# A change to a kernel

A Trainium2 kernel in raw Bass. Each change is traced through the code before it is run; then its result is given, and at the end why.

## The inputs

From the reference program:

~~~python
D_MODEL = 1024
BATCH = 1
SEQ = 512
DEPTH = 1
CHUNK = 64
POOL_WIDTH = 1024
POOL_WINDOWS = (2, 4, 8, 16)
POOL_GROUPS = len(POOL_WINDOWS)
POOL_GROUP_WIDTH = POOL_WIDTH // POOL_GROUPS
HGRN_WIDTH = 1024
HGRN_EXPAND = 128
HGRN_HEADS = HGRN_WIDTH // HGRN_EXPAND
HGRN_HEAD_V = HGRN_WIDTH // HGRN_HEADS
MIX_WIDTH = POOL_WIDTH + HGRN_WIDTH
IN_WIDTH = 2 * POOL_WIDTH + 4 * HGRN_WIDTH
EPS = 1e-6
N_BRANCH = 4
BRANCH_WIDTH = 512
Q_BLOCK = 128
GM_GROUPS = 4
GM_CHUNK = 128
GM_GROUP_DIM = BRANCH_WIDTH // GM_GROUPS
DSA_HEADS = 4
DSA_HEAD_DIM = BRANCH_WIDTH // DSA_HEADS
DSA_LATENT = 128
IDX_HEADS = 4
IDX_DIM = 64
TOPK_MAX = 256
CONV_WIDTH = 3
FOX_HEADS = 4
FOX_HEAD_DIM = BRANCH_WIDTH // FOX_HEADS
W = BRANCH_WIDTH
IN_SPLITS = (
    W, W, W,
    W, DSA_LATENT, IDX_HEADS * IDX_DIM, IDX_DIM, IDX_HEADS, W,
    W, W, W, W,
    W, W, W, FOX_HEADS, W,
    N_BRANCH * D_MODEL,
)
IN_WIDTH_2 = sum(IN_SPLITS)
_drawn_inputs = setup_inputs
def setup_inputs(seed=0):
    out = dict(first_inputs(seed))
    for name, value in second_inputs(seed + 1).items():
        if name != "x":
            out[name + "_2"] = value
    return out
def setup_inputs(seed=0):
    import zlib
    import numpy as np
    out = dict(_drawn_inputs(seed))
    spreads = {}
    factors = {'ada_b': 4.162,
     'pool_scale': 5.148,
     'hgrn_norm_w': 4.024,
     'norm_post_w': 3.37,
     'gm_ln_g_2': 21.889,
     'gm_ln_b_2': 51.127,
     'gm_b_s_2': 10.353,
     'dsa_kv_g_2': 8.0,
     'fox_b_f_2': 29.96}
    for name, (base, spread) in spreads.items():
        noise = np.random.default_rng([zlib.crc32(name.encode()), seed]).standard_normal(out[name].shape)
        drawn = base * np.exp(spread * noise) if base else spread * noise
        out[name] = __import__('jax').numpy.asarray(drawn.astype(out[name].dtype))
    for name, factor in factors.items():
        out[name] = (out[name] * factor).astype(out[name].dtype)
    return out
~~~

## The kernel

This version passes the check below. Parts that the changes do not touch are left out, as marked.

~~~python
import numpy as np
import concourse.bass as bass
from concourse import mybir
from contextlib import ExitStack
P = 128
S = 512
TT = S // P
D = 1024
KT = D // P
HEADS = 8
C = 64
NC = S // C
EPS = 1e-6
U = 1024
RING = 5
SPLITS = 4
AHEAD = SPLITS - 1
NEG = -1.0e30
# ... lines 19 to 25 stand in the diff
ORDER += [("q", j) for j in range(6)]
for g in range(4):
    ORDER += [("u", 2 * g), ("u", 2 * g + 1), ("gp", 2 * g), ("gp", 2 * g + 1),
              ("gate_ada", 2 * g), ("gate_ada", 2 * g + 1)]
    ORDER += {0: [("q", 6)], 1: [("f", 7)], 2: [("q", 7)], 3: [("i", j) for j in range(4)]}[g] + [("pw", g)]
ORDER += [("i", j) for j in range(4, 8)] + [("gh", j) for j in range(8)]
ORDER += [("wo", j) for j in range(16)]
# ... lines 33 to 38 left out
for j in range(KT):
    ORDER += [("ga", 4 * j), ("ga", 4 * j + 1), ("br", 2 * j), ("ga", 4 * j + 2), ("ga", 4 * j + 3), ("br", 2 * j + 1)]
ORDER += [("w2", j) for j in range(8)]
ADA = ("ada", "gate_ada")
FETCH += ORDER[KT:]
UNIT = {u: n for n, u in enumerate(ORDER)}
FIRST_PAIR, LAST_PAIR = 2, 2 * KT - 1
# ... lines 46 to 51 left out
HALF = S // 2
T_STEP = {step: i + 1 for i, step in enumerate([(1, "full"), (2, "full"), (1, "lo"), (2, "lo"), (3, "full"), (4, "full"),
                                               (4, "lo"), (3, "lo")])}
M_SPLIT_AT = {("sa", LAST_PAIR): 0, ("sb", LAST_PAIR): 1, ("sc", LAST_PAIR): 2, ("w2", 0): 3}
def raw_done(u):
    if u[0] == "ga" and u[1] >= 2 * FIRST_PAIR:
        return STEP["sc" if u[1] % 2 else "sd", u[1] // 2]
    return STEP[u]
# ... lines 60 to 68 stand in the diff
def wo_pair(j):
    return j if j < 8 else (j + 4) % 8
def ada_count(kind, j):
    return 16 * (kind == "gate_ada") + j + 1
GATES = ("gp", "gh", "az", "bz", "cz", "dz")
PANELS = ("f", "q", "u", "gp", "gh", "bq", "au", "az", "bz", "cc", "cx", "cb", "cz", "dq", "dk", "dz", "ga")
PAIRS = ("pw", "br")
# ... lines 76 to 80 left out
for _kind, _j in USED:
# ... lines 82 to 87 left out
    if _kind == "fk" and _j:
        continue
    for _i in range(TT if _kind in TOKEN_UNITS or _kind == "fk" else 2 if _kind in PAIRS else 1):
# ... lines 91 to 93 left out
def to_split(k):
    if k < KT - 1:
        return [k + 1]
    return [KT, KT + 1, KT + 2] if k == KT - 1 else [k + AHEAD] if k + AHEAD < len(USED) else []
# ... lines 98 to 151 left out
for _name, _n in (("c", 8), ("ada_b", 16), ("pre_w", 8), ("pool_scale", 8), ("lb", 8), ("nw", 1),
                  ("conv_w", 12)):
    PAR[_name] = slice(_at, _at + _n)
    _at += _n
NPAR = _at
def program(nc, dram, out):
    f32, f32r, bf16, i32 = mybir.dt.float32, mybir.dt.float32r, mybir.dt.bfloat16, mybir.dt.int32
    ALU, ACT, AX = mybir.AluOpType, mybir.ActivationFunctionType, mybir.AxisListType
    with ExitStack() as ctx:
# ... lines 161 to 183 left out
        R_HT = take(32768)
        R_B, R_K, R_Q, R_V, R_MP = (take(16384) for _ in range(5))
# ... lines 186 to 195 left out
        def cols(n):
# ... lines 197 to 208 left out
        hT_full = at("hT_full", R_Q, [P, KT, S])
        hT_hi = at("hT_hi", R_HT, [P, KT, S], f32r)
        hT_lo = at("hT_lo", R_HT + 16384, [P, KT, S], f32r)
# ... lines 212 to 305 left out
        acc = [ctx.enter_context(nc.psum_tensor(f"acc{n}", [P, S], f32)) for n in range(4)]
        side = [ctx.enter_context(nc.psum_tensor(f"side{n}", [P, S], f32)) for n in range(4)]
        def sem(name):
            return ctx.enter_context(nc.semaphore(name))
# ... lines 310 to 314 left out
        hi_made, lo_made = sem("hi_made"), sem("lo_made")
# ... lines 316 to 321 left out
        x_rstd, xT_made, xT_copied = sem("x_rstd"), sem("xT_made"), sem("xT_copied")
        mod_summed, h_full, h_hi, h_lo = sem("mod_summed"), sem("h_full"), sem("h_hi"), sem("h_lo")
        x_squared, x0_made, x7_made = sem("x_squared"), sem("x0_made"), sem("x7_made")
# ... lines 325 to 343 left out
        tiles_made, f_heads_made = sem("tiles_made"), sem("f_heads_made")
# ... lines 345 to 373 left out
        def wait_tile(eng, end, t):
            if t < TT - 1:
                eng.wait_ge(tiles_made, (TT - 1) * GROUP_ENDS.index(end) + t + 1)
            else:
                eng.wait_ge(unit_used, STEP[end] + 1)
        def split_at(k):
            if USED[k] == ("bs", 0):
                return first_hi[:, :], first_lo[:, :]
            return w_hi[:, k % SPLITS, :], w_lo[:, k % SPLITS, :]
# ... lines 383 to 397 left out
        def banks_of(p):
            return side if p % 2 == 0 else acc
# ... lines 400 to 407 left out
        def _(sp):
            for kind, j in FETCH:
                if kind == "x":
                    sp.dma_start(x_in[:, j, :], dram["x"][j * P:(j + 1) * P, :]).then_inc(x_here[j], 16)
                    continue
                if kind == "ada":
# ... lines 414 to 421 stand in the diff
                if n >= RING:
                    last = ORDER[n - RING]
                    if last[0] == "gate_ada":
                        sp.wait_ge(ada_summed, ada_count(*last))
                    else:
                        sp.wait_ge(lo_made, raw_done(last) + 1)
# ... lines 428 to 432 left out
                sp.dma_start(raw[:, n % RING, 0:width], src).then_inc(raw_in[n % RING], 16)
            out_tiles = out.rearrange("(t p) d -> p t d", p=P)
            for t in range(TT):
                sp.wait_ge(left_made, t + 1)
                sp.wait_ge(out_made, t + 1)
                sp.dma_start(out_tiles[:, t, :], x2[t]).then_inc(stored, 16)
            sp.wait_ge(stored, 16 * TT)
        @block.gpsimd
        def _(pool):
# ... lines 442 to 463 left out
            pool.wait_ge(h_lo, KT)
# ... lines 465 to 473 left out
            pool.wait_ge(ms_made, HEADS)
# ... lines 475 to 496 left out
            for half in (slice(0, S), slice(S, D)):
# ... lines 498 to 502 left out
        def _(act):
# ... lines 504 to 508 left out
            def split_hi(k):
# ... lines 510 to 521 left out
                nc.scalar.activation(split_at(k)[0][:, 0:WIDTH.get(kind, U)], strip_of(k), ACT.Copy).then_inc(hi_made, 1)
# ... lines 523 to 525 left out
            nc.scalar.activation(tmp8, par[:, PAR["c"]], ACT.Exp, scale=-1.0).then_inc(c_exp, 1)
# ... lines 527 to 529 left out
            def rstd_of_x(t):
                then(nc.scalar.activation(rstd[:, t:t + 1], ss[:, t:t + 1], ACT.Ln, scale=1.0 / D, bias=EPS))
                then(nc.scalar.activation(rstd[:, t:t + 1], rstd[:, t:t + 1], ACT.Exp, scale=-0.5))
                nc.scalar.activation(turn_x[:, t, :], ident[:, :], ACT.Copy, scale=rstd[:, t:t + 1]).then_inc(x_rstd, 1)
            act.wait_ge(consts, 2)
            square_x(0)
            rstd_of_x(0)
            act.wait_ge(x_squared, 1)
            rstd_of_x(1)
            for t in (2, 3):
                square_x(t)
                rstd_of_x(t)
            def copy_xT(kt):
# ... lines 543 to 554 stand in the diff
                nc.scalar.activation(hT_full[:, kt, :], src, ACT.Identity, scale=scale, bias=shift).then_inc(h_full, 1)
            def weigh_strips(kt):
                j = 2 * kt
                act.wait_ge(ada_in[j % ADA_RING], 16 * (j // ADA_RING + 1))
                act.wait_ge(mod_summed, kt - 1)
                for strip in BY_ACT[kt]:
                    nc.scalar.activation(ada_acc[:, kt % 2, strip, :], ada_tile(j)[:, strip * 256:(strip + 1) * 256],
                                         ACT.Copy, scale=silu_c[:, strip:strip + 1]).then_inc(strip_weighed, 1)
            split_hi(0)
            modulate_h(0)
            for kt in XT_COPIES:
# ... lines 566 to 568 left out
            def copy_out(dst, result, by, **more):
                nc.scalar.activation(dst, acc[result % 4][:, :], ACT.Copy, **more).then_inc(by, 1)
            def enter_second_block():
                def square_y(t):
                    wait_tile(act, ("wo", 15), t)
                    nc.scalar.activation(y_squares[:, :], acc[(RESULT["wo", 1] + t) % 4][:, :], ACT.Square,
                                         accum_out=ss_y[:, 4 + t:5 + t]).then_inc(y_squared, 1)
                def rstd_of_y(t):
                    act.wait_ge(y_squared, t + 1)
                    then(nc.scalar.activation(rstd_y[:, t:t + 1], ss_y[:, 4 + t:5 + t], ACT.Ln, scale=1.0 / D,
                                              bias=ss_y[:, 8 + t:9 + t]))
                    nc.scalar.activation(rstd_y[:, t:t + 1], rstd_y[:, t:t + 1], ACT.Exp, scale=-0.5).then_inc(y_rstd, 1)
                def rstd_of_x2(t):
                    act.wait_ge(x2_made, t + 1)
                    then(nc.scalar.activation(x2_squares[:, :], x2[t], ACT.Square, accum_out=ss_h[:, t:t + 1]))
                    then(nc.scalar.activation(rstd_h[:, t:t + 1], ss_h[:, t:t + 1], ACT.Ln, scale=1.0 / D, bias=EPS))
                    nc.scalar.activation(rstd_h[:, t:t + 1], rstd_h[:, t:t + 1], ACT.Exp, scale=-0.5).then_inc(x2_rstd, 1)
                def upper_h2(t):
                    for n in (2 * t, 2 * t + 1):
                        act.wait_ge(x2T_made, n + 1)
                        half = n % 2
                        nc.scalar.activation(hT_hi[:, 4 * half:4 * half + 4, t * P:(t + 1) * P],
                                             side[n % 4][:, :].rearrange("p (k s) -> p k s", s=P), ACT.Copy)\
# ... lines 592 to 612 left out
            def side_slot(slot):
                for s in TURN_AT.get(slot, []):
                    n, w = BANK2.index(("turn", s)), (s // 4 % TT + 1) * P
# ... lines 616 to 618 left out
                    nc.scalar.activation(probsT[:, s % 2, 0:w], side[2][:, 0:w], ACT.Copy).then_inc(bank2_read, 1)
                for s in SUM_AT.get(slot, []):
                    if s % 4 == 3:
                        q = s // 4
                        act.wait_ge(summed, s + 1)
                        if s < SPARSE:
                            if q:
                                act.wait_ge(turned, BANK2.index(("up", q - 1)) + 1)
                            nc.scalar.activation(lat_out[:, :], side[3][:, :], ACT.Copy).then_inc(bank3_read, 1)
                        else:
                            tok = slice((q % TT) * P, (q % TT + 1) * P)
                            nc.scalar.activation(y_raw["d"][:, :, tok], side[3][:, :].rearrange("p (h s) -> p h s", s=P),
                                                 ACT.Copy).then_inc(bank3_read, 1)
                if slot in UP_AT:
                    q = UP_AT[slot]
                    n = BANK2.index(("up", q))
                    act.wait_ge(turned, n + 1)
                    nc.scalar.activation(y_raw["b"][:, :, q * P:(q + 1) * P],
                                         side[2][:, :].rearrange("p (h s) -> p h s", s=P), ACT.Copy).then_inc(bank2_read, 1)
                for s in SCORES_AT.get(slot, []):
                    w = (s // 4 % TT + 1) * P
                    act.wait_ge(max_made, s + 1)
                    if s >= 2:
                        act.wait_ge(turned, BANK2.index(("turn", s - 2)) + 1)
                    nc.scalar.activation(probs[:, s % 2, 0:w], side[s % 2][:, 0:w], ACT.Exp, bias=top_neg[:, s:s + 1],
                                         accum_out=row_sum[:, s:s + 1]).then_inc(exp_made, 1)
            def gate_sigmoid(n):
                act.wait_ge(silu_bound, n + 1)
                then(nc.scalar.activation(gate_e(n), gate_e(n), ACT.Ln))
                nc.scalar.activation(gate_e(n), gate_e(n), ACT.Exp, scale=-1.0).then_inc(silu_sig, 1)
            def upper_parts(kind, j, n):
                done_head = n - 2 if n else -1
                if done_head >= 0:
                    act.wait_ge(o_final, done_head + 1)
                    nc.scalar.activation(mixh_hi[done_head], o_sb[:, :], ACT.Copy).then_inc(mixh_hi_made, 1)
                if kind == "gh":
                    act.wait_ge(kT_made, j + 1)
                    wait_freed(act, RESULT["pw", 3] + 1)
                    nc.scalar.activation(mixp_hi[:, j, :], mix_pool[:, j, :], ACT.Copy).then_inc(mixp_hi_made, 1)
            def rstd_of_head(n):
                act.wait_ge(ms_made, n + 1)
                then(nc.scalar.activation(o_sq[:, :], side[3][:, :], ACT.Ln, scale=1.0 / P, bias=EPS))
                nc.scalar.activation(o_sq[:, :], o_sq[:, :], ACT.Exp, scale=-0.5).then_inc(o_rstd, 1)
            def copy_keys(n):
                act.wait_ge(kT_made, n + 1)
                nc.scalar.activation(k_decT[:, :, :], side[0][:, 0:S - P].rearrange("p (t k) -> p t k", t=TT - 1), ACT.Copy)\
# ... lines 665 to 667 left out
            def spread_near(pair):
# ... lines 669 to 671 left out
                for b in range(P // B):
                    nc.scalar.activation(blocks(attn[pair], b, b), near[pair][b * B:(b + 1) * B, :, :], ACT.Copy)
            def copy_outer(m):
                act.wait_ge(scores_made, m + 1)
                pair, l = m // NL, m % NL
                if l == NS:
                    ps = side[LEVEL_BANKS[m][0] % 4]
                    for b in (0, 2):
                        ins = nc.scalar.activation(blocks(attn[pair], b, b + 1),
                                                   ps[b * B:(b + 1) * B, :].rearrange("p (n s) -> p n s", s=B), ACT.Copy)
                    ins.then_inc(outer_copied, 1)
                else:
                    for i, use in enumerate(LEVEL_BANKS[m]):
                        nc.scalar.activation(
                            attn[pair][0:C, 2 * i:2 * i + 2, :].rearrange("p h (t o s) -> p (h t) o s", o=2, s=C)[:, :, 1, :],
                            side[use % 4][0:C, :].rearrange("p (n s) -> p n s", s=C), ACT.Copy).then_inc(outer_copied, 1)
            gates = 0
            finals = [0]
            before = None
# ... lines 691 to 701 stand in the diff
                if before in GATES and (kind, j) != ("wo", 0):
                    gate_sigmoid(gates - 1)
                before = kind
                g = DIFF_AT.get((kind, j))
                if g is not None:
                    act.wait_ge(d_made, g + 1)
                    if g:
                        act.wait_ge(unit_used, STEP["pw", g - 1] + 1)
                    nc.scalar.activation(d_hi[:, :, :], sums[(g + 1) % 2][:, :, 0:S], ACT.Copy).then_inc(d_hi_made, 1)
                for h in GATES_AT.get((kind, j), []):
                    act.wait_ge(f_bound, h + 1)
                    then(nc.scalar.activation(forget_g[:, h, :], forget_g[:, h, :], ACT.Ln))
                    nc.scalar.activation(forget_g[:, h, :], forget_g[:, h, :], ACT.Exp, scale=-1.0).then_inc(f_sig, 1)
# ... lines 715 to 721 left out
                if n in range(HEADS):
                    copy_keys(n)
                upper_parts(kind, j, n)
                if (kind, j) not in EARLIER and (kind, j) not in GROUP_ENDS and k >= KT and kind not in ("sa", "br"):
                    act.wait_ge(unit_used, k + 1)
                if (kind, j) == ("fk", KT - 1):
                    for h in range(HEADS - 1):
                        if h < HEADS - 2:
                            act.wait_ge(f_heads_made, h + 1)
                        else:
                            act.wait_ge(unit_used, k + 1)
                        nc.scalar.activation(forget_g[:, h, :], (acc + side)[h][:, :], ACT.Exp, scale=-1.0)\
                            .then_inc(freed["act"] if h < 4 else side_f_read, 1)
                if kind == "f":
                    nc.scalar.activation(forget_g[:, j, :], acc[RESULT[kind, j] % 4][:, :], ACT.Exp, scale=-1.0)\
                        .then_inc(freed["act"], 1)
                if kind == "q":
                    nc.scalar.activation(queries[:, j, :], acc[RESULT[kind, j] % 4][:, :], ACT.Copy)\
                        .then_inc(freed["act"], 1)
                if kind == "u":
                    if j >= 2:
                        act.wait_ge(d_lo_made, j // 2)
                    nc.scalar.activation(u_pad[:, j % 2, 16:], acc[RESULT[kind, j] % 4][:, :], ACT.Copy)\
                        .then_inc(freed["act"], 1)
                if kind in GATES:
                    if gates:
                        wait_freed(act, RESULT[GATE_ORDER[gates - 1]])
                    nc.scalar.activation(gate_e(gates), acc[RESULT[kind, j] % 4][:, :], ACT.Exp, scale=-1.0)\
# ... lines 750 to 753 left out
                if (kind, j % 4) == ("i", 3):
                    act.wait_ge(d_lo_made, 4)
                    for t in range(TT):
                        r = RESULT["i", j // 4] + t
                        wait_tile(act, (kind, j), t)
                        nc.scalar.activation(values[:, t, (j // 4) * S:(j // 4 + 1) * S], acc[r % 4][:, :], ACT.Copy)\
                            .then_inc(freed["act"], 1)
                if n in range(1, HEADS + 1):
# ... lines 762 to 765 left out
                    nc.scalar.activation(o_sb[:, :], side[3][:, :], ACT.Copy).then_inc(o_squared, 1)
                if (kind, j) == ("wo", 7):
                    for t in range(TT):
                        r = RESULT["wo", 0] + t
                        wait_tile(act, (kind, j), t)
                        nc.scalar.activation(y_left[:, t, :], acc[r % 4][:, :], ACT.Copy).then_inc(freed["act"], 1)
# ... lines 772 to 778 left out
                if (kind, j) == ("bs", 3):
                    for t in range(TT):
                        wait_tile(act, (kind, j), t)
                        nc.scalar.activation(side_tok[:, t, :], acc[(RESULT["bs", 0] + t) % 4][:, 0:SIDE], ACT.Copy)\
# ... lines 783 to 787 left out
                    then(nc.scalar.activation(rstd_kv, ss_kv, ACT.Ln, scale=1.0 / P, bias=EPS))
                    nc.scalar.activation(rstd_kv, rstd_kv, ACT.Exp, scale=-0.5).then_inc(lat_rstd, 1)
                if kind == "bq":
                    copy_out(lat_q[:, j, :], r, freed["act"])
                    if j == 0:
                        act.wait_ge(idxT_made, 1)
                        for n, dst in enumerate((latT[:, :], idx_qT[:, 0, :], idx_qT[:, 1, :], idx_kT[:, :])):
                            nc.scalar.activation(dst, side[n][:, :], ACT.Copy).then_inc(idxT_copied, 1)
# ... lines 796 to 809 left out
                if (kind, j) == ("av", 3):
# ... lines 811 to 816 left out
                    nc.scalar.activation(rstd_v, rstd_v, ACT.Exp, scale=-0.5).then_inc(bn_rstd, 1)
# ... lines 818 to 831 left out
                for _ in range(finals_at(k)):
                    act.wait_ge(y_final, finals[0] + 1)
                    name, kt = FINAL[finals[0]]
                    nc.scalar.activation(y_hi[name][:, kt, :], y_tmp[:, :], ACT.Copy).then_inc(y_hi_made, 1)
# ... lines 836 to 838 left out
                if slot == FORGET_AT:
                    act.wait_ge(fgt_abs, 1)
                    then(nc.scalar.activation(forget[:, 1, :], forget[:, 1, :], ACT.Exp, scale=-1.0))
                    nc.scalar.activation(forget[:, 1, :], forget[:, 1, :], ACT.Ln, bias=1.0).then_inc(fgt_ln, 1)
                    act.wait_ge(fgt_sum, 1)
                    nc.scalar.activation(forget_r[0:4, :], forget[:, 0, :], ACT.Copy, scale=-1.0).then_inc(fgt_hi, 1)
                if kind == "ga":
                    if j >= 2:
                        wait_freed(act, RESULT["br", (j - 2) // 2] + j % 2)
                    nc.scalar.activation(sig[:, j % 2, :], acc[r % 4][:, :], ACT.Sigmoid).then_inc(freed["act"], 1)
                if (kind, j) in (("dq", 2), ("dq", 3)):
                    n = j - 1
                    act.wait_ge(t_step, T_STEP[n, "full"])
                    nc.scalar.activation(t_hi[n][:, :, :], t_full[n][:, :, :], ACT.Copy).then_inc(t_hi_made, 1)
                if (kind, j) == ("ga", 3):
                    act.wait_ge(t_step, T_STEP[4, "full"])
                    nc.scalar.activation(t_hi[4][:, :, :], t_full[4][:, :, :], ACT.Copy).then_inc(t_hi_made, 1)
                    act.wait_ge(t_step, T_STEP[3, "full"])
                    nc.scalar.activation(quarter(hT_hi, 0, 1), t3_full[:, :, :], ACT.Copy).then_inc(t_hi_made, 1)
                p = j - FIRST_PAIR
                if kind == "sa":
# ... lines 860 to 862 left out
                    else:
                        act.wait_ge(t_step, T_STEP[3, "lo"])
                    nc.scalar.activation(gate_a[:, 0:HALF], banks_of(j)[0][:, 0:HALF], ACT.Copy).then_inc(part_kept, 1)
                if kind == "sb":
                    nc.scalar.activation(gate_a[:, HALF:], banks_of(j)[0][:, 0:HALF], ACT.Copy).then_inc(part_kept, 1)
                if kind == "br" and p >= 0:
                    act.wait_ge(part_made, 3 * p + 3)
                    nc.scalar.activation(gate_b[:, :], banks_of(j)[0][:, 0:HALF], ACT.Copy).then_inc(part_kept, 1)
# ... lines 871 to 892 left out
                if (kind, j) == ("w2", 7):
                    act.wait_ge(left_scaled, 1)
                    for t in range(TT):
# ... lines 896 to 898 left out
                        then(nc.scalar.activation(rstd_o[:, t:t + 1], ss_o[:, 4 + t:5 + t], ACT.Ln, scale=1.0 / D,
                                                  bias=rstd_o[:, 4 + t:5 + t]))
# ... lines 901 to 906 left out
        def _(dve):
# ... lines 908 to 924 left out
            def sum_modulation(kt, part):
                j = 2 * kt + part
                mine = [strip for strip in range(4 * part, 4 * part + 4) if strip not in BY_PE.get(kt, [])]
                for strip in mine:
# ... lines 929 to 937 left out
                    else:
                        if strip == 5:
                            dve.wait_ge(ada_summed, ada_count("ada", 2 * kt))
# ... lines 941 to 952 left out
                if part:
                    dve.wait_ge(ada_summed, ada_count("ada", j))
# ... lines 955 to 958 left out
            def modulate(kt):
                shift, scale = mod[:, kt:kt + 1], mod[:, 8 + kt:9 + kt]
                dve.wait_ge(mod_summed, kt + 1)
# ... lines 962 to 968 left out
            def lower_h(kt):
                dve.wait_ge(h_full, kt + 1)
                dve.wait_ge(h_hi, kt + 1)
                nc.vector.tensor_tensor(out=hT_lo[:, kt, :], in0=hT_full[:, kt, :], in1=hT_hi[:, kt, :].bitcast(f32),
                                        op=ALU.subtract).then_inc(h_lo, 1)
            def split_lo(k):
# ... lines 975 to 984 left out
                dve.wait_ge(hi_made, k + 1)
                hi, lo = split_at(k)
                nc.vector.tensor_tensor(out=lo[:, 0:width], in0=strip_of(k), in1=hi[:, 0:width].bitcast(f32),
                                        op=ALU.subtract).then_inc(lo_made, 1)
            def combine(k):
# ... lines 990 to 1002 left out
                if kind == "sd":
                    dve.wait_ge(combined, 3 * (n - 1) + 1)
                    dve.wait_ge(lo_made, STEP["sa", j] + 1)
# ... lines 1006 to 1011 left out
            def make_tokens(kind, j):
                hi = {(r, c): quarter(hT_hi, r, c).bitcast(f32) for r in (0, 1) for c in (0, 1)}
                lo = {(r, c): quarter(hT_lo, r, c).bitcast(f32) for r in (0, 1) for c in (0, 1)}
# ... lines 1015 to 1018 left out
                if (kind, j) == ("dq", 2):
                    dve.wait_ge(t_step, T_STEP[1, "full"])
                    then(nc.vector.tensor_tensor(out=full[2], in0=hi[1, 1], in1=full[1], op=ALU.subtract))
                    nc.vector.tensor_tensor(out=full[2], in0=full[2], in1=lo[1, 1], op=ALU.add).then_inc(t_step, 1)
# ... lines 1023 to 1030 left out
                if (kind, j) == ("ga", 2):
                    dve.wait_ge(t_step, T_STEP[2, "lo"])
# ... lines 1033 to 1039 left out
                if (kind, j) == ("br", 1):
                    dve.wait_ge(t_step, T_STEP[3, "full"])
                    dve.wait_ge(t_hi_made, 4)
                    nc.vector.tensor_tensor(out=quarter(hT_lo, 0, 1), in0=t3_full[:, :, :],
                                            in1=quarter(hT_hi, 0, 1).bitcast(f32), op=ALU.subtract).then_inc(t_step, 1)
# ... lines 1045 to 1075 left out
            def window_sums(g):
# ... lines 1077 to 1079 left out
                for r in range(g + 1):
                    dst, shift = sums[r % 2], 1 << r
# ... lines 1082 to 1190 left out
            def enter_second_block():
                def make_x2(t):
                    r = RESULT["wo", 1] + t
                    dve.wait_ge(y_rstd, t + 1)
                    then(nc.vector.scalar_tensor_tensor(out=x2[t][:, S:D], in0=acc[r % 4][:, :],
# ... lines 1196 to 1207 left out
                def lower_h2(t):
                    for n in (2 * t, 2 * t + 1):
                        dve.wait_ge(h2_hi_made, n + 1)
                        half = n % 2
                        tiles = (slice(None), slice(4 * half, 4 * half + 4), slice(t * P, (t + 1) * P))
                        nc.vector.tensor_tensor(out=hT_lo[tiles], in0=side[n % 4][:, :].rearrange("p (k s) -> p k s", s=P),
                                                in1=hT_hi[tiles].bitcast(f32), op=ALU.subtract).then_inc(h2_made, 1)
# ... lines 1215 to 1230 left out
            def side_slot(slot):
                for s in SCORES_AT.get(slot, []):
                    w = (s // 4 % TT + 1) * P
                    dve.wait_ge(logits_made, s + 1)
                    col = slice(s, s + 1)
# ... lines 1236 to 1287 left out
            dve.wait_ge(silu_made, 1)
            dve.wait_ge(x_here[1], 16)
            nc.vector.tensor_tensor_reduce(out=squares[:, :], in0=x_in[:, 1, :], in1=x_in[:, 1, :], scale=1.0, scalar=0.0,
                                           op0=ALU.mult, op1=ALU.add, accum_out=ss[:, 1:2]).then_inc(x_squared, 1)
            sum_modulation(0, 0)
            sum_modulation(0, 1)
            modulate(0)
# ... lines 1295 to 1302 stand in the diff
            gates = 0
            finals = [0]
            before = (None, 0)
            for k, (kind, j) in enumerate(USED):
                if k + 1 < KT:
                    modulate(k + 1)
                    if k + 2 < KT:
# ... lines 1310 to 1312 left out
                    lower_h(k + 1)
# ... lines 1314 to 1369 left out
                if (kind, j) == ("fk", KT - 2):
                    make_constants()
                for h in range(HEADS - 1) if (kind, j) == ("fk", KT - 1) else [7] if kind == "f" else []:
                    if h in range(4, 7):
                        dve.wait_ge(side_f_read, h - 3)
                    else:
                        wait_freed(dve, RESULT["f", 7] if h == 7 else RESULT["fk", 0] + h)
# ... lines 1377 to 1385 left out
                if kind == "pw":
                    dve.wait_ge(unit_used, k + 1)
                    wait_freed(dve, RESULT["gp", 2 * j + 1])
                    for o in range(2):
                        r = RESULT["pw", j] + o
                        nc.vector.scalar_tensor_tensor(out=mix_pool[:, 2 * j + o, :], in0=acc[r % 4][:, :],
# ... lines 1392 to 1395 left out
                if n in range(1, HEADS + 1):
                    split_squares(n - 1)
                if n in range(HEADS):
# ... lines 1399 to 1579 left out
        def _(pe):
            def weights(k, first=True):
                if first:
                    pe.wait_ge(lo_made, k + 1)
                return split_at(k)
# ... lines 1585 to 1588 left out
            def product(ps, w, x, first, last):
                nc.tensor.matmul(ps, w[0], x[0], start=first, stop=False)
                nc.tensor.matmul(ps, w[0], x[1], start=False, stop=False)
                return nc.tensor.matmul(ps, w[1], x[0], start=False, stop=last)
            def quarters(ps, w, col, x, first=True, last=True):
                for kt in range(4):
                    cols, out_ = slice(col + kt * P, col + (kt + 1) * P), ps[:, 0:HALF]
# ... lines 1596 to 1602 left out
            def strassen(k, kind, j):
# ... lines 1604 to 1618 left out
                if kind == "sb":
                    w = weights(k)
                    if p == 0:
                        pe.wait_ge(t_step, T_STEP[2, "lo"])
# ... lines 1623 to 1625 left out
                if kind == "br":
                    hi, lo = weights(k)
# ... lines 1628 to 1631 left out
                    for o in range(2):
                        if o == 1:
                            w = weights(k + 1)
                            pe.wait_ge(part_kept, 3 * p + 2)
                            if p == 0:
                                pe.wait_ge(t_step, T_STEP[3, "lo"])
                            quarters(ps[0], w, 0, h[0, 1], first=False).then_inc(part_made, 1)
                        name = "abcd"[2 * (j % 2) + o]
                        for kt in range(4):
                            cols = slice((4 * o + kt) * P, (4 * o + kt + 1) * P)
# ... lines 1642 to 1644 left out
                if kind == "sc":
                    w = weights(k)
                    pe.wait_ge(part_kept, 3 * p + 3)
                    if p == 0:
                        pe.wait_ge(t_step, T_STEP[4, "lo"])
# ... lines 1650 to 1654 left out
            def panel(k, kind, j, early=None, midway=None):
                hi, lo = weights(k)
                ps = bank(RESULT[kind, j])
                for kt in range(KT):
# ... lines 1659 to 1662 left out
                    cols = slice(kt * P, (kt + 1) * P)
# ... lines 1664 to 1666 left out
            def token_units(k, kind, j, source, width, x_ready=None, tile_done=None, early=None):
                per, count = TOKEN_UNITS[kind], TOGETHER.get((kind, j), 1)
                for t in range(TT):
# ... lines 1670 to 1673 left out
                    for i in range(count - 1, -1, -1):
                        hi, lo = weights(k - i, t == 0)
                        first, last = (j - i) % per == 0, (j - i) % per == per - 1
# ... lines 1677 to 1687 left out
                        for a in range(2):
                            x = source(2 * ((j - i) % per) + a)
                            cols = slice(a * width, (a + 1) * width)
# ... lines 1691 to 1754 left out
            def head_output(n):
# ... lines 1756 to 1758 left out
                for t in range(TT):
                    cols = slice(t * P, (t + 1) * P)
# ... lines 1761 to 1763 left out
                for c in range(1, TT):
                    cols = slice(c * P, (c + 1) * P)
# ... lines 1766 to 1795 left out
            def sum_values(s):
                n = BANK2.index(("turn", s))
# ... lines 1798 to 1809 left out
            def logits(s):
# ... lines 1811 to 1813 left out
                tok = slice(q * P, (q + 1) * P)
                if s >= 2:
                    pe.wait_ge(exp_made, s - 1)
                if s < SPARSE:
# ... lines 1818 to 1822 left out
                    bias = sel_of[q] if q else causal16[:, :]
                    ins = nc.tensor.matmul(ps[:, 0:w], ident16[:, :], bias, start=False, stop=True)
# ... lines 1825 to 1834 left out
            def side_slot(slot):
# ... lines 1836 to 1848 left out
                if slot in UP_AT:
                    q = UP_AT[slot]
                    n = BANK2.index(("up", q))
# ... lines 1852 to 1869 left out
            def turn_tile(t, kt):
                return nc.tensor.matmul((acc + side)[kt][:, t * P:(t + 1) * P], x_in[:, t, kt * P:(kt + 1) * P],
                                        turn_x[:, t, :], start=True, stop=True)
            def sum_mod(kt):
                direct, j = BY_PE.get(kt, []), 2 * kt + 1
                if direct:
                    pe.wait_ge(ada_in[j % ADA_RING], 16 * (j // ADA_RING + 1))
                    pe.wait_ge(silu_made, 1)
                if kt:
                    pe.wait_ge(scale_made, kt)
                for o in range(2):
                    ps = side[3][:, 8 * o + kt:8 * o + kt + 1]
                    for strip in direct:
                        at_ = (strip % 4) * 256 + o * P
                        nc.tensor.matmul(ps, ada_tile(j)[:, at_:at_ + P], silu_c[:, strip:strip + 1],
                                         start=(strip == direct[0]), stop=False)
                    pe.wait_ge(mod_ready, kt + 1)
                    ins = nc.tensor.matmul(ps, ada_acc[:, kt % 2, 0, o * P:(o + 1) * P], ones[:, 0:1],
                                           start=not direct, stop=True)
                ins.then_inc(mod_summed, 1)
# ... lines 1890 to 1902 stand in the diff
            ins.then_inc(x7_made, 1)
            for k, (kind, j) in enumerate(USED):
                if (kind, j) in EARLIER:
# ... lines 1906 to 1927 stand in the diff
                          (lambda: transpose_keys(head)) if head in range(HEADS) else None)
                if kind in ("i", "bs", "av", "dv"):
                    token_units(k, kind, j, lambda kt: (hT_hi[:, kt, :], hT_lo[:, kt, :]), SIDE if kind == "bs" else S,
                                x_ready=h2_tile if (kind, j) == ("bs", 2) else None)
                if kind in ("sa", "sb", "sc", "sd") or (kind == "br" and j >= FIRST_PAIR):
                    strassen(k, kind, j)
                elif kind == "br":
                    hi, lo = weights(k)
                    for o in range(2):
                        name = "abcd"[2 * (j % 2) + o]
                        pe.wait_ge(y_made, 1 + FINAL.index((name, 3)))
                        ps = bank(RESULT[kind, j] + o)
                        for kt in range(4):
                            cols = slice((4 * o + kt) * P, (4 * o + kt + 1) * P)
                            ins = product(ps[:, :], (hi[:, cols], lo[:, cols]),
# ... lines 1943 to 1947 left out
                if kind == "pw":
                    pe.wait_ge(d_lo_made, j + 1)
                    hi, lo = weights(k)
                    for o in range(2):
                        ps = bank(RESULT[kind, j] + o)
                        for a in range(2):
                            cols = slice(a * 256 + o * P, a * 256 + (o + 1) * P)
                            ins = product(ps[:, :], (hi[:, cols], lo[:, cols]), (d_hi[:, a, :], d_lo[:, a, :]),
                                          a == 0, a == 1)
                    ins.then_inc(unit_used, 1)
                if kind == "wo":
# ... lines 1959 to 1962 left out
                    def mixed_tile(kt, right=j // 8):
                        kt = 2 * wo_pair(8 * right + kt // 2) + kt % 2
                        return (mixp_hi[:, kt, :], mixp_lo[:, kt, :]) if kt < KT else \
                            (mixh_hi[kt - KT], mixh_lo[:, kt - KT, :])
# ... lines 1967 to 1971 left out
                if head in range(1, HEADS + 1):
                    head_output(head - 1)
                if head in range(HEADS):
# ... lines 1975 to 1987 left out
                if kind == "bq" and j:
                    pe.wait_ge(idxT_copied, 4)
                    w = (j + 1) * P
                    for h in range(4):
                        if j > 1:
                            pe.wait_ge(relu_made, 4 * (j - 2) + h + 1)
                        rows = slice((h % 2) * 64, (h % 2 + 1) * 64)
# ... lines 1995 to 2081 left out
~~~

## The check

Each version is built for the chip and then run in the instruction-level simulator with its race detector on. The run must end, and the outputs must be finite and agree with the reference within bounds. A version can fail by a data race, a semaphore race, a deadlock, NaN or inf, wrong values, a read of memory that it has not written, or a refusal by the build. The simulator fills memory that was never written with NaN and refuses most reads of bytes that still belong to an earlier tile.

## Change 1, to the kernel above

~~~diff
--- before.py
+++ after.py
@@ -19,7 +19,7 @@
 OUTSIDE = -3.0e38
 TAKEN = -3.3e38
 SIDE = 128 + 256 + 64 + 4 + 4
-FETCH = [("x", 0), ("x", 1), ("ada", 0), ("x", 2), ("ada", 1), ("x", 3), ("fk", 0), ("ada", 2), ("ada", 3)]
+FETCH = [("x", 0), ("x", 1), ("ada", 0), ("x", 2), ("x", 3), ("ada", 1), ("fk", 0), ("ada", 2), ("ada", 3)]
 for kt in range(1, KT):
     FETCH += [("fk", kt)] + [("ada", j) for j in (2 * kt + 2, 2 * kt + 3) if j < 2 * KT]
 ORDER = [u for u in FETCH if u[0] == "fk"]
@@ -60,9 +60,9 @@
 STEP = {u: k for k, u in enumerate(USED)}
 ADA_RING = 8
 EARLY_WORK = 14
-BY_PE = {1: [6, 7]}
+BY_PE = {0: [5, 6, 7], 1: [6, 7]}
 BY_ACT = {kt: [0, 1] for kt in range(2, KT)}
-XT_COPIES = [1, 2, 7, 3, 4, 5, 6]
+XT_COPIES = [1, 2, 3, 4, 5, 6, 7]
 WIDTH = {"fk": 7 * P, "pw": 512, "bs": 2 * SIDE, "sd": 512}
 TOKEN_UNITS = {"i": 4, "wo": 8, "bs": 4, "av": 4, "dv": 4, "w2": 4}
 GROUP_ENDS = [u for u in USED if u[0] in TOKEN_UNITS and u[1] % TOKEN_UNITS[u[0]] == TOKEN_UNITS[u[0]] - 1]
@@ -414,8 +414,8 @@
                     last = j - ADA_RING
                     if last >= 0:
                         sp.wait_ge(ada_summed, ada_count("ada", last))
-                        if last == 3:
-                            sp.wait_ge(mod_summed, 2)
+                        if last in (1, 3):
+                            sp.wait_ge(mod_summed, last // 2 + 1)
                     sp.dma_start(ada_tile(j), dram["ada"][j, :, :]).then_inc(ada_in[j % ADA_RING], 16)
                     continue
                 n = UNIT[kind, j]
@@ -543,12 +543,12 @@
                 act.wait_ge(xT_made, kt) if kt < 7 else act.wait_ge(x7_made, 1)
                 nc.scalar.activation(hT_full[:, kt, :], (acc + side)[kt][:, :], ACT.Copy).then_inc(xT_copied, 1)
             def modulate_h(kt):
-                if kt == 0:
-                    act.wait_ge(h_full, 1)
-                    nc.scalar.activation(hT_hi[:, 0, :], hT_full[:, 0, :], ACT.Copy).then_inc(h_hi, 1)
-                    return
                 act.wait_ge(scale_made, kt + 1)
                 scale, shift = scale_a[:, kt:kt + 1], mod[:, kt:kt + 1]
+                if kt == 0:
+                    act.wait_ge(x0_made, 1)
+                    nc.scalar.activation(hT_hi[:, 0, :], acc[0][:, :], ACT.Identity, scale=scale, bias=shift).then_inc(h_hi, 1)
+                    return
                 act.wait_ge(xT_copied, XT_COPIES.index(kt) + 1)
                 src = hT_full[:, kt, :]
                 nc.scalar.activation(hT_hi[:, kt, :], src, ACT.Identity, scale=scale, bias=shift).then_inc(h_hi, 1)
@@ -691,11 +691,11 @@
             for k, (kind, j) in enumerate(USED):
                 if k + 2 < KT:
                     weigh_strips(k + 2)
-                if k + 1 < KT:
-                    modulate_h(k + 1)
                 if (kind, j) not in (("wo", 14), ("wo", 15)):
                     for later_k in to_split(k):
                         split_hi(later_k)
+                if k + 1 < KT:
+                    modulate_h(k + 1)
                 n = HEAD_AT.get((kind, j))
                 if n is not None and n >= 2:
                     rstd_of_head(n - 2)
@@ -1295,8 +1295,8 @@
             dve.wait_ge(scale_made, 1)
             dve.wait_ge(x0_made, 1)
             nc.vector.tensor_scalar(hT_full[:, 0, :], acc[0][:, :], scale_a[:, 0:1], mod[:, 0:1], ALU.mult, ALU.add)                .then_inc(h_full, 1)
+            lower_h(0)
             split_lo(0)
-            lower_h(0)
             sum_modulation(1, 0)
             sum_modulation(1, 1)
             sum_modulation(2, 0)
@@ -1890,13 +1890,13 @@
             for _ in range(EARLY_WORK):
                 nc.tensor.matmul(acc[0][:, 0:P], ident[:, :], ident[:, :], start=True, stop=True)
             for t in range(TT):
-                if t == TT - 1:
-                    sum_mod(0)
                 pe.wait_ge(x_rstd, t + 1)
                 for kt in range(KT - 1):
                     ins = turn_tile(t, kt)
                     if t == TT - 1:
                         ins.then_inc(xT_made if kt else x0_made, 1)
+                        if kt == 0:
+                            sum_mod(0)
             pe.wait_ge(scale_made, 1)
             for t in range(TT):
                 ins = turn_tile(t, KT - 1)
@@ -1906,22 +1906,48 @@
                     continue
                 head = HEAD_AT.get((kind, j))
                 if kind == "fk":
-                    hi, lo = weights(k)
-                    pe.wait_ge(h_lo, j + 1)
-                    for h in range(HEADS - 1):
-                        cols = slice(h * P, (h + 1) * P)
-                        if j == 0:
+                    hi, lo = split_at(k)
+                    def head_part(h, w, x, start, stop):
+                        return nc.tensor.matmul((acc + side)[h][:, :], w[:, h * P:(h + 1) * P], x[:, j, :],
+                                                start=start and j == 0, stop=stop and j == KT - 1)
+                    def upper(h):
+                        return head_part(h, hi, hT_hi, True, False)
+                    def lower_x(h):
+                        return head_part(h, hi, hT_lo, False, False)
+                    def lower_w(h):
+                        return head_part(h, lo, hT_hi, False, True)
+                    pe.wait_ge(hi_made, k + 1)
+                    pe.wait_ge(h_hi, j + 1)
+                    if j == 0:
+                        pe.wait_ge(h_full, 1)
+                        for h in range(HEADS - 1):
                             if h:
                                 pe.wait_ge(xT_copied, XT_COPIES.index(h) + 1)
-                        ins = product((acc + side)[h][:, :], (hi[:, cols], lo[:, cols]), (hT_hi[:, j, :], hT_lo[:, j, :]),
-                                      j == 0, j == KT - 1)
-                        if j == KT - 1 and h < HEADS - 2:
-                            ins.then_inc(f_heads_made, 1)
-                        if h == 2 and j == 0:
-                            pe.wait_ge(xT_copied, XT_COPIES.index(7) + 1)
-                            sum_mod(1)
-                        if h == 4 and j + 2 < KT:
-                            sum_mod(j + 2)
+                            upper(h)
+                            if h >= 1:
+                                pe.wait_ge(h_lo, 1)
+                                lower_x(h - 1)
+                            if h >= 3:
+                                pe.wait_ge(lo_made, 1)
+                                lower_w(h - 3)
+                        lower_x(HEADS - 2)
+                        pe.wait_ge(xT_copied, XT_COPIES.index(7) + 1)
+                        sum_mod(1)
+                        for h in range(HEADS - 4, HEADS - 1):
+                            ins = lower_w(h)
+                    else:
+                        for h in range(HEADS - 1):
+                            upper(h)
+                        if j + 1 < KT:
+                            sum_mod(j + 1)
+                        pe.wait_ge(h_lo, j + 1)
+                        for h in range(HEADS - 1):
+                            lower_x(h)
+                        pe.wait_ge(lo_made, k + 1)
+                        for h in range(HEADS - 1):
+                            ins = lower_w(h)
+                            if j == KT - 1 and h < HEADS - 2:
+                                ins.then_inc(f_heads_made, 1)
                     ins.then_inc(unit_used, 1)
                 if kind in PANELS:
                     panel(k, kind, j, (lambda: head_mean_squares(head - 2)) if head in range(2, HEADS) else None,
~~~

### Trace

1. The hunks in order.
- H1: `FETCH` swaps `("ada", 1)` and `("x", 3)`; SP issue order, `x_here[3]`, `ada_in[1]`.
- H2: `BY_PE` gains `0: [5, 6, 7]`; `XT_COPIES` becomes 1..7; touches `side[3]`, `ada_tile(1)`, `xT_copied`.
- H3: SP waits `mod_summed` for `last` 1 and 3.
- H4: ACT `modulate_h(0)` reads PSUM `acc[0]` after `scale_made`≥1 and `x0_made`≥1, writes `hT_hi[:, 0, :]`; the wait on `h_full` is removed.
- H5: ACT `modulate_h(k + 1)` moves behind `split_hi`.
- H6: DVE `lower_h(0)` moves ahead of `split_lo(0)`.
- H7: PE `sum_mod(0)` moves behind `turn_tile(3, 0)`.
- H8: the `fk` products are split into `upper`, `lower_x`, `lower_w`; `sum_mod(j + 1)` replaces `sum_mod(j + 2)`; new waits on `hi_made`, `h_hi`, `h_full`.

2. H1. Each load has its own semaphore (`x_here[j]`, `ada_in[j % 8]`), and neither load carries a wait. `ORDER` keeps only the `fk` units of `FETCH`, so ring slots do not move.

3. H2 and H3. `sum_mod(0)` has `direct = [5, 6, 7]`, j = 1. It waits `ada_in[1]`≥16 and `silu_made`≥1. `at_` = 256, 512, 768 plus o·128; the largest end is 768+128+128 = 1024, the tile width implied by four strips of 256. DVE's `mine` for (0, 1) shrinks to [4]; the lines that increment `ada_summed` and `mod_ready` are left out. Is slot 1 refilled under PE's read? j = 9 gives `last` = 1 and waits `mod_summed`≥1; j = 11 gives `last` = 3 and waits ≥2. The increment rides on the last matmul of `sum_mod`, and the Trainium skill, "TensorE: Matmul & The Clock Gate", states that matmuls finish in program order. Both refills come after the reads.

4. H4 with the DVE line in H6's context. Bank `acc[0]` is written by `turn_tile(t, 0)`, t = 0..3; the last one does `then_inc(x0_made, 1)`. Then `sum_mod(0)` raises `mod_summed` to 1, and DVE `modulate(0)` waits on it; the `scale_made` increment is in left-out lines. The readers are:
- DVE: `dve.wait_ge(scale_made, 1)`, `dve.wait_ge(x0_made, 1)`, `tensor_scalar(hT_full[:, 0, :], acc[0][:, :], ...)`, then `h_full` = 1.
- ACT: `act.wait_ge(scale_made, 1)`, `act.wait_ge(x0_made, 1)`, `activation(hT_hi[:, 0, :], acc[0][:, :], ACT.Identity, ...)`, then `h_hi` = 1.
The ACT operand is legal: ScalarE reads PSUM, and Identity with pointer scale and bias stands in the kt ≥ 1 path. `scale_a` and `mod` column 0 are covered by `scale_made`≥1.

5. Does anything order those two readers? Before the change ACT waited `h_full`≥1 and read SBUF `hT_full`; that wait went with the removed block. DVE's next wait on ACT is `h_hi`≥1 in `lower_h(0)`, after its read. DVE's earlier lines (`sum_modulation(0, ·)`, `modulate(0)`) cannot wait on `h_hi`, which would be a cycle, since ACT needs `scale_made` first. ACT's preceding `split_hi(0)` cannot wait on `h_full` in the printed scheme either: it copies a weight strip, and its waits are left out. Both reads are released by the same event, `scale_made` reaching 1, because `x0_made` is raised earlier in PE order. Both cover the whole bank, 128 partitions × 512 fp32. The Trainium skill, "PSUM — Partial Sum Buffer", states that two engines on one bank × quadrant at once raise a collision error, ScalarE read against VectorE read included, and that colliding readers mostly get wrong data. This is an unordered PSUM bank conflict, present on every schedule.

6. H7. After `turn_tile(3, 0)` PE runs `sum_mod(0)` into `side[3]` columns 0 and 8, then `turn_tile(3, 1..6)` into `acc[1..3]`, `side[0..2]`. `sum_mod(0)` needs `mod_ready`≥1 from DVE, whose `sum_modulation(0, ·)` precedes any wait on `xT_made`. `turn_tile(t, 7)` overwrites `side[3]` only after `pe.wait_ge(scale_made, 1)`. While ACT and DVE read `acc[0]`, PE writes other banks, so TensorE is not a third party to step 5.

7. H8, j = 0. `upper(0)` starts `acc[0]` afresh after `h_hi`≥1 (ACT read done) and `h_full`≥1 (DVE read done). `upper(h)` waits `xT_copied`≥h for h = 1..6, matching the new `XT_COPIES`. Counts per head: `upper` 0..6; `lower_x` 0..5 in the loop plus 6; `lower_w` 0..3 in the loop plus `range(4, 7)`. Every bank gets three products, `upper` first with `start`. `h_lo`≥1 needs `lower_h(0)`, which needs only `h_full` and `h_hi`; `lo_made`≥1 needs `hi_made`≥1 from `split_hi(0)`. `sum_mod(1)` writes `side[3]` after `xT_copied`≥7, the copy of bank 7, and `scale_made`≥1. No cycle arises.

8. H8 with H5, j = 1. PE waits `hi_made`≥2 and `h_hi`≥2. ACT at k = 0 runs `weigh_strips(2)` (`mod_summed`≥1), `split_hi(1)`, `modulate_h(1)` (`scale_made`≥2). That needs `mod_summed`≥2 from `sum_mod(1)`, issued in j = 0. PE then issues `sum_mod(2)`, needing `scale_made`≥2 and `mod_ready`≥3; DVE runs `sum_modulation(2, 0)` before its loop, the rest is left out. `h_lo`≥2 comes from `lower_h(1)` at DVE k = 0.

9. Middle and last trips. ACT k = 1: `weigh_strips(3)` waits `mod_summed`≥2, met. ACT k = 2: `weigh_strips(4)` waits ≥3, from `sum_mod(2)` in j = 1, which needs `h_hi`≥2 from k = 0. In general `modulate_h(k + 1)` needs `mod_summed`≥k+2 from `sum_mod(k + 1)` in j = k, which needs only `h_hi`≥k+1 and `hi_made`≥k+1. `sum_mod` is called for 0, 1, then 2..7 at j = 1..6, in order, total 8. At j = 7 `stop` falls on `lower_w`; `f_heads_made` rises 6 times for h = 0..5 and `unit_used` on h = 6, as ACT's waits expect. `split_hi(k + 1)` ahead of `modulate_h` can depend only on earlier units and its load; its waits are left out.

10. H6. `lower_h(0)` waits `h_full`≥1 and `h_hi`≥1 before reading both SBUF operands. `hT_lo` is the difference of the two separately computed values, so hi + lo still equals `hT_full`, and values hold.

11. Weighing. The printed waits show no cycle, the product counts are complete, and the ada ring is guarded. The remaining fault is step 5: ACT's new read of `acc[0]` and DVE's `tensor_scalar` read of the same bank share their release and have no order between them. It arises at the first modulation, ahead of all `fk` products. The uncertainty is whether the race detector counts read against read on a PSUM bank; the check lists bank conflicts among data races. The forecast is a failure by PSUM bank conflict on `acc[0]`.

Verdict before the run: it fails with a data race (chance of passing: 27 in 100).

### Result

The version failed with a data race.

~~~text
PsumBankConflict: PSUM bank conflict (core 0): DVE READ(acc0) and the earlier Activation READ(acc0) both use PSUM bank 0, partitions 0-31, and nothing orders them: the earlier instruction is Activation instruction #19 and engine DVE is only synchronized with Activation instructions through #17.
Prior Instruction I-710 : ACT Activation wait:S[x0_made]>=1 out=[dt.float32r@hT_hi_68_set:[[4096, 128], [1, 512]]] in=[dt.float32@acc0_set:[[512, 128], [1, 512]], dt.float32@small_56_set+24:[[384, 128], [1, 1]], dt.float32@small_56_set+40:[[384, 128], [1, 1]], 0] func=ActivationFunctionType.Identity  update:S[h_hi]++1
Current Instruction I-2709 : DVE TensorScalarPtr wait:S[x0_made]>=1 out=[dt.float32@hT_full_67_set:[[4096, 128], [1, 512]]] in=[dt.float32@acc0_set:[[512, 128], [1, 512]], dt.float32@small_56_set+40:[[384, 128], [1, 1]], dt.float32@small_56_set+24:[[384, 128], [1, 1]]] op0=AluOpType.mult reverse0=False op1=AluOpType.add reverse1=False apply_transpose=False is_tensor_scalar_addr=False is_scalar_tensor_tensor=False is_tensor_tensor_scan=False negate_second_output=False  update:S[h_full]++1
~~~

## Trying a fix

Step 5 found it: I-710 is ACT's Identity read of acc0, Activation #19, and I-2709 is DVE's TensorScalarPtr read; DVE is synchronized only through #17. A wait on h_full before ACT's read orders the pair and keeps ACT's direct read of acc[0].

~~~diff
--- before.py
+++ after.py
@@ -548,4 +548,5 @@
                 if kt == 0:
                     act.wait_ge(x0_made, 1)
+                    act.wait_ge(h_full, 1)
                     nc.scalar.activation(hT_hi[:, 0, :], acc[0][:, :], ACT.Identity, scale=scale, bias=shift).then_inc(h_hi, 1)
                     return
~~~

DVE raises h_full on completing its read of acc[0], so ACT reads afterwards. DVE needs only scale_made and x0_made for that read, so no cycle arises. PE still waits for h_hi and h_full before upper(0). ACT's later h_full increments now follow the first one. The remaining risk is a fault hidden behind the early stop, in the reordered fk products or in left-out waits and side[3] reads. Chance of passing: 80 in 100.

The patched version passed the check.

The run confirms that one wait on `h_full` closes the conflict and that nothing behind it fails the check; the patched version was not run on a chip. It cures the fault: ACT still reads `acc[0]` directly and gives up only the overlap with DVE's read. The forecast names only the waits that stand directly before DVE's read. DVE's earlier waits, on `silu_made`, `x_here[1]` and `mod_summed` among others, some in left-out lines, also come before it; the patched version's run shows that they close no cycle.

## Why change 1 failed

The rule comes from the Trainium skill, "PSUM — Partial Sum Buffer": two engines may not touch one bank × quadrant at once, read against read included.

DVE's read also stands in the passing kernel. There ACT never read `acc[0]` at this point: `copy_xT` covers banks 1 to 7, and `modulate_h(0)` waited `h_full`≥1 and copied SBUF `hT_full`.

A chip would be harmed whenever the reads overlap: the same page reports `PSUM_COLLISION`, status 1004, and mostly wrong data for colliding readers (not run here).

The trace in hindsight. Step 5 decided it, on the two readers listed in step 4. The result settles step 11's doubt: the detector counts read against read on a PSUM bank.

One clause of step 11 is false: the check as printed names a data race but does not list bank conflicts among data races; it is the result that files this conflict as one.

Step 5's "present on every schedule" holds for the missing order, not for an overlap in time. Its exclusion of a wait inside `split_hi(0)` rested on left-out lines; the message confirms that no order exists.

Steps 3, 6, 8 and 9 leaned on left-out increments and waits (`mod_ready`, `scale_made`, `split_hi`); the patched version keeps those parts of the change and passed, so their conclusions hold in the simulator. It also keeps ACT's direct read, so step 10's conclusion that values hold is borne out within the check's bounds. One clause of step 9 is false: `sum_mod(k + 1)` in trip j = k does not need only `h_hi`≥k+1 and `hi_made`≥k+1. It also waits `scale_made`≥k+1 and `mod_ready`≥k+2, in trip 0 it stands behind `h_lo`≥1, `lo_made`≥1 and `xT_copied`≥7, and in later trips behind the waits of the trips before.

To carry over. When a change moves an ACT or DVE operand from an SBUF copy to the PSUM bank it came from, list every other engine that reads or writes that bank in the same quadrants, and find what orders each of them against the moved read. A shared wait on the producer orders neither reader against the other.
